# A change to a kernel

A Trainium2 kernel in raw Bass. Each change is traced through the code before it is run; then its result is given, and at the end why.

## The inputs

From the reference program:

~~~python
D_MODEL = 1024
BATCH = 1
SEQ = 512
DEPTH = 1
N_META = 16
BLOCK = 128
LEAD = BLOCK
FOX_HD = 64
FOX_HEADS = D_MODEL // FOX_HD
FOX_W = FOX_HEADS * FOX_HD
RET_HEADS = 4
RET_DK = D_MODEL // (2 * RET_HEADS)
RET_DV = 2 * RET_DK
RET_QK = RET_HEADS * RET_DK
RET_V = RET_HEADS * RET_DV
D_FF = ((8 * D_MODEL // 3 + 127) // 128) * 128
IN_SIZES = (FOX_W, FOX_W, FOX_W, FOX_HEADS, RET_QK, RET_QK, RET_V, RET_V, D_MODEL, D_MODEL)
N_IN = sum(IN_SIZES)
IN_SPLITS = [int(s) for s in np.cumsum(IN_SIZES)[:-1]]
EPS = 1e-6
GN_EPS = 1e-5
ROPE_BASE = 10000.0
FORGET_BIAS_INIT = 3.0
NEG = -1e30
_first_inputs = first_inputs
_narrow_inputs = first_inputs
CHUNK = 64
EPS_2 = 1e-5
N_BRANCH = 2
GMLP_BLOCK = 128
GMLP_WIDTH = 1024
GMLP_GROUPS = 8
GMLP_GDIM = GMLP_WIDTH // GMLP_GROUPS
SSM_INNER = 2 * D_MODEL
SSM_HEAD_DIM = 64
SSM_HEADS = SSM_INNER // SSM_HEAD_DIM
SSM_GROUPS = 4
SSM_HPG = SSM_HEADS // SSM_GROUPS
SSM_STATE = 128
SSM_CONV = 4
SSM_CHUNK = CHUNK
def setup_inputs(seed=0):
    out = dict(first_inputs(seed))
    for name, value in second_inputs(seed + 1).items():
        if name != "x":
            out[name + "_2"] = value
    for name, value in third_inputs(seed + 2).items():
        if name != "x":
            out[name + "_3"] = value
    return out
def setup_inputs(seed=0):
    import zlib
    import numpy as np
    out = dict(_drawn_inputs(seed))
    spreads = {}
    factors = {}
    for name, (base, spread) in spreads.items():
        noise = np.random.default_rng([zlib.crc32(name.encode()), seed]).standard_normal(out[name].shape)
        drawn = base * np.exp(spread * noise) if base else spread * noise
        out[name] = jnp.asarray(drawn.astype(out[name].dtype))
    for name, factor in factors.items():
        out[name] = (out[name] * factor).astype(out[name].dtype)
    return out
~~~

## The kernel

This version passes the check below. Parts that the changes do not touch are left out, as marked.

~~~python
from contextlib import ExitStack
import numpy as np
import concourse.bass as bass
from concourse import mybir
F32 = mybir.dt.float32
ALU = mybir.AluOpType
ACT = mybir.ActivationFunctionType
AX = mybir.AxisListType
P = 128
T = 512
META = 16
TM = T + META
HEAD_ROWS = 32
HALF = TM // 2
NT = T // P
D = 1024
KD = D // P
FF = 2816
KF = FF // P
WEIGHT_SLOTS = 4
# ... lines 21 to 23 left out
def cols(buf, start, width, rows=P, row0=0):
    if isinstance(start, int):
        return buf[row0:row0 + rows, start:start + width]
    return buf[row0:row0 + rows, bass.ds(start, width)]
def steps(eng, n, unroll):
    rounds = n // unroll
# ... lines 30 to 48 left out
    def take(self, total):
        entry = self.free.pop(0)
        signal = Signal(entry[0], entry[1])
        self.free.append([entry[0], entry[1] + total])
        return signal
class Chain:
    def __init__(self, eng, signal, before=0):
        self.eng, self.sem, self.before, self.n = eng, signal, before, 0
# ... lines 57 to 61 left out
class Product:
    def __init__(self, stream, weights, kt, slots, columns, width, ksplit=1):
        self.stream, self.kt, self.slots, self.columns, self.width, self.ksplit = stream, kt, slots, columns, width, ksplit
        self.view = weights.rearrange("(k p) n -> p k n", p=P)
        self.parts = len(columns(0))
        self.first = stream.slots_planned
# ... lines 68 to 77 left out
    def slot(self, u):
        s = self.slot_of(u)
        return self.stream.ring[:, s * SLOT:s * SLOT + self.kt * self.width].rearrange("p (k n) -> p k n", n=self.width)
# ... lines 81 to 92 left out
    def send_rest(self, eng):
        rounds = self.slots // WEIGHT_SLOTS
# ... lines 95 to 103 left out
    def wait_full(self, pe, i, u):
        s = self.slot_of(u)
        pe.wait_ge(self.stream.full[s], CREDIT + self.loads[s] + (i + 1) * 16 * self.parts)
    def done(self, group):
        return self.stream.used, CREDIT + self.first + (group + 1) * self.ksplit
class WeightStream:
    def __init__(self, nc, ctx):
        self.ring = ctx.enter_context(nc.sbuf_tensor("weight_ring", [P, WEIGHT_SLOTS * SLOT], F32))
        self.full = [ctx.enter_context(nc.semaphore(f"weight_slot_full_{s}")) for s in range(WEIGHT_SLOTS)]
        self.used = ctx.enter_context(nc.semaphore("weight_slots_used"))
        self.loads = [0] * WEIGHT_SLOTS
        self.slots_planned = 0
        self.plans = []
        self.at = 0
    def run(self, eng, ahead=True):
# ... lines 119 to 128 left out
class Kernel:
    def __init__(self, nc, ctx):
        self.nc = nc
        self.sems = Semaphores(nc, ctx, 40)
        self.stream = WeightStream(nc, ctx)
        self.ps = ctx.enter_context(nc.psum_tensor("psum", [P, 8 * T], F32))
        self.ctx = ctx
    def bank(self, b, width=T, rows=P, at=0):
        return self.ps[0:rows, b * T + at:b * T + at + width]
    def sb(self, ctx, name, width, rows=P):
        return ctx.enter_context(self.nc.sbuf_tensor(name, [rows, width], F32))
def halves(K, pair, ct, rows=P):
# ... lines 141 to 144 left out
def product_t(K, plan, src, stride, col_tiles, evacuated, meta=False, rows=P, banks=0):
    def program(pe):
        per = WEIGHT_SLOTS // plan.ksplit
        for i, k, u in steps(pe, plan.slots, WEIGHT_SLOTS):
            part, pair = u % plan.ksplit, (u // plan.ksplit) % 2
# ... lines 150 to 166 left out
def product_n(K, plan, src, stride, width, evacuated, meta=False):
    def program(pe):
        for i, k, u in steps(pe, plan.slots, WEIGHT_SLOTS):
            pair = u % 2
# ... lines 171 to 182 left out
            last.then_inc(K.stream.used, 1)
    return program
def rmsnorm_t(K, x, out, stride, gain, eps, meta=False):
# ... lines 186 to 189 left out
    with ExitStack() as ctx:
        r = K.sb(ctx, f"rms_scale_{nc.next_id()}", TM)
        block = ctx.enter_context(nc.Block())
        @block.scalar
        def _(act):
            for j in range(KD):
                c = slice(j * stride, j * stride + width)
                act.activation(out[:, c], x[:, c], ACT.Square).then_inc(squared.h, 1)
            act.wait_ge(*shifted(1))
            act.activation(r[:, 0:width], r[:, 0:width], ACT.Sqrt).then_inc(rooted.h, 1)
# ... lines 200 to 209 left out
        def _(dve):
            dve.wait_ge(*summed(1))
            dve.tensor_scalar(r[:, 0:width], K.ps[:, 0:width], 1.0 / D, eps, ALU.mult, ALU.add).then_inc(shifted.h, 1)
# ... lines 213 to 219 left out
def swiglu(K, u, stride, x, up, down, meta=False):
# ... lines 221 to 224 left out
    with ExitStack() as ctx:
        hidden = K.sb(ctx, f"ffn_hidden_{nc.next_id()}", KF * width)
        gated = K.sb(ctx, f"ffn_gate_{nc.next_id()}", 2 * width)
        block = ctx.enter_context(nc.Block())
        @block.sync
        def _(sync):
            K.stream.run(sync)
            K.stream.run(sync)
        @block.tensor
        def _(pe):
            product_t(K, up, u, stride, 2, [products], meta)(pe)
            pe.wait_ge(*products(up.groups))
            product_t(K, down, hidden, width, 1, [added], meta)(pe)
        @block.scalar
        def _(act):
            for i, k, s in steps(act, up.groups, WEIGHT_SLOTS):
                pair = s % 2
                act.wait_ge(*up.done(k))
                act.wait_ge(*products(k - 1))
                gate = gated[:, pair * width:(pair + 1) * width]
                if meta:
                    act.activation(split(gate), halves(K, pair, 0), ACT.Silu).then_inc(silus.h, 1)
                else:
                    act.activation(gate, K.bank(2 * pair), ACT.Silu).then_inc(silus.h, 1)
        @block.vector
        def _(dve):
            for i, k, s in steps(dve, up.groups, WEIGHT_SLOTS):
                pair = s % 2
# ... lines 253 to 259 left out
            for i, k, s in steps(dve, down.groups, WEIGHT_SLOTS):
                pair = s % 2
                dve.wait_ge(*down.done(k))
# ... lines 263 to 267 left out
def head_norm_t(K, tiles, tables, eps):
# ... lines 269 to 275 left out
    with ExitStack() as ctx:
# ... lines 277 to 280 left out
        block = ctx.enter_context(nc.Block())
# ... lines 282 to 284 left out
        def _(sync):
            sync.dma_start(gather[:, :], tables["head_gather"]).then_inc(landed.h, 16)
            sync.dma_start(scatter[:, :], tables["head_scatter"]).then_inc(landed.h, 16)
        @block.scalar
        def _(act):
            for k in range(0, n, 2):
                if k >= PLACES:
                    act.wait_ge(*summed(k - PLACES + 1))
                act.activation(square_of(k), tiles[k][0], ACT.Square).then_inc(squared[0].h, 1)
            act.wait_ge(*shifted(1))
            act.activation(r[:, 0:full], r[:, 0:full], ACT.Sqrt).then_inc(rooted.h, 1)
# ... lines 296 to 319 left out
        def _(dve):
            for k in range(1, n, 2):
                if k >= PLACES:
                    dve.wait_ge(*summed(k - PLACES + 1))
                dve.tensor_tensor(square_of(k), tiles[k][0], tiles[k][0], ALU.mult).then_inc(squared[1].h, 1)
            dve.wait_ge(*summed(n))
            dve.tensor_scalar(r[:, 0:full], K.ps[0:HEAD_ROWS, 0:full], 1.0 / 64, eps, ALU.mult, ALU.add).then_inc(shifted.h, 1)
# ... lines 327 to 336 left out
def load_vectors(K, rows):
    nc = K.nc
    total = sum(n for _, _, n in rows)
    tiles = -(-total // P)
    K.vectors = K.sb(K.ctx, "vector_columns", tiles * P)
    K.column = {}
    pieces, at = [], 0
    for name, src, n in rows:
        K.column[name] = at
        done = 0
# ... lines 347 to 354 left out
        block = ctx.enter_context(nc.Block())
        @block.sync
        def _(sync):
            sync.wait_ge(*cleared(1))
            for t, r, src, n in pieces:
                sync.dma_start(rows_sb[r:r + n, t * P:(t + 1) * P], src).then_inc(landed.h, 16)
        @block.tensor
        def _(pe):
            pe.wait_ge(*landed(16 * len(pieces)))
            for t in range(tiles):
                last = pe.transpose(K.bank(t // 4, P, P, (t % 4) * P), rows_sb[:, t * P:(t + 1) * P], K.ident[:, :])
            last.then_inc(turned.h, 1)
        @block.vector
        def _(dve):
            dve.memset(rows_sb[:, :], 0.0).then_inc(cleared.h, 1)
            dve.wait_ge(*turned(1))
            dve.tensor_copy(K.vectors[:, :], K.ps[:, 0:tiles * P])
def vector(K, name):
    return lambda j=0: cols(K.vectors, K.column[name] + j, 1)
def load_x(K, x, meta, buf, stride):
    nc = K.nc
    landed, turned, copied = K.sems.take(32), K.sems.take(KD), K.sems.take(KD)
    with ExitStack() as ctx:
        rows = K.sb(ctx, "x_rows", NT * D)
        meta_rows = K.sb(ctx, "meta_rows", D, META)
        block = ctx.enter_context(nc.Block())
        @block.sync
        def _(sync):
            sync.dma_start(rows[:, :].rearrange("p (t d) -> p t d", d=D), x.rearrange("(t p) d -> p t d", p=P))\
                .then_inc(landed.h, 16)
            sync.dma_start(meta_rows[:, :], meta).then_inc(landed.h, 16)
        @block.tensor
        def _(pe):
            pe.wait_ge(*landed(32))
            for j in range(KD):
                pe.wait_ge(*copied(j - 1))
                b = 2 * (j % 2)
                for t in range(NT):
                    pe.transpose(K.bank(b, P, P, t * P), rows[:, t * D + j * P:t * D + (j + 1) * P], K.ident[:, :])
                pe.transpose(K.bank(b + 1, META), meta_rows[:, j * P:(j + 1) * P], K.ident[0:META, 0:META])\
                    .then_inc(turned.h, 1)
        @block.vector
        def _(dve):
            for j in range(KD):
# ... lines 399 to 405 stand in the diff
        block = ctx.enter_context(nc.Block())
        @block.tensor
        def _(pe):
            for j in range(tiles):
# ... lines 410 to 416 stand in the diff
            for j in range(tiles):
                dve.wait_ge(*turned(j + 1))
                dve.tensor_copy(dst[:, j * T:(j + 1) * T], K.bank(j % 2)).then_inc(copied.h, 1)
def project_t(K, plan, src, stride, dst, dst_stride, meta=False, func=None, bias=None, rows=P, col_tiles=2,
              ring_follows=True):
    nc = K.nc
    read = K.sems.take(plan.groups)
    with ExitStack() as ctx:
        block = ctx.enter_context(nc.Block())
        @block.sync
        def _(sync):
            K.stream.run(sync, ring_follows)
        @block.tensor
        def _(pe):
            product_t(K, plan, src, stride, col_tiles, [read], meta, rows)(pe)
        @block.scalar
        def _(act):
            for i, k, u in steps(act, plan.groups, WEIGHT_SLOTS):
                pair = u % 2
                act.wait_ge(*plan.done(k))
# ... lines 437 to 445 left out
def project_n(K, plan, src, stride, dst, width, total, meta_dst=None, func=None):
    nc = K.nc
    read = K.sems.take(plan.groups)
    with ExitStack() as ctx:
        block = ctx.enter_context(nc.Block())
        @block.sync
        def _(sync):
            K.stream.run(sync)
        @block.tensor
        def _(pe):
            product_n(K, plan, src, stride, width, [read], meta_dst is not None)(pe)
        @block.scalar
        def _(act):
            for i, k, u in steps(act, plan.groups, WEIGHT_SLOTS):
                pair = u % 2
                act.wait_ge(*plan.done(k))
# ... lines 462 to 464 left out
                if meta_dst is not None:
                    last = act.activation(cols(meta_dst, k * width, width, META), K.bank(4 + pair, width, META), ACT.Copy)
                last.then_inc(read.h, 1)
def add_product(K, plan, src, stride, x, x_stride):
    nc = K.nc
    added = K.sems.take(plan.groups)
    with ExitStack() as ctx:
        block = ctx.enter_context(nc.Block())
        @block.sync
        def _(sync):
            K.stream.run(sync)
        @block.tensor
        def _(pe):
            product_t(K, plan, src, stride, 2, [added])(pe)
        @block.vector
        def _(dve):
            for i, k, u in steps(dve, plan.groups, WEIGHT_SLOTS):
                dve.wait_ge(*plan.done(k))
                for ct in range(2):
# ... lines 484 to 491 stand in the diff
        @block.sync
        def _(sync):
            K.stream.run(sync)
            K.stream.run(sync)
        @block.tensor
        def _(pe):
# ... lines 498 to 513 stand in the diff
                last.then_inc(weighed.h, 1)
                dve.wait_ge(*weighed(k + 1))
                dve.wait_ge(*first(plan_a.groups))
                for ct in range(2):
                    a, b = cols(gate_a, (k * 2 + ct) * T, T), cols(gate_b, (k * 2 + ct) * T, T)
                    last = dve.tensor_tensor(a, a, b, ALU.add)
                last.then_inc(summed.h, 1)
# ... lines 521 to 524 left out
def forget_sums(K, plan, u, bias, ncB):
# ... lines 526 to 529 left out
    H = FOX_HEADS
    with ExitStack() as ctx:
# ... lines 532 to 534 left out
        block = ctx.enter_context(nc.Block())
        @block.sync
        def _(sync):
            sync.dma_start(b[:, :], bias.rearrange("(h a) -> h a", a=1)).then_inc(bias_landed.h, 16)
            K.stream.run(sync)
# ... lines 540 to 550 left out
        def _(dve):
            chain = Chain(dve, own)
            dve.wait_ge(*plan.done(0))
# ... lines 554 to 556 left out
            chain(dve.tensor_scalar(z[:, 0:META], K.bank(1, META, H, HALF - META), b[:, 0:1], -1.0, ALU.add, ALU.mult))
# ... lines 558 to 563 left out
            for h in range(H):
                dve.wait_ge(*spread(h - 1))
                dve.tensor_scalar(row[:, (h % 2) * TM:(h % 2 + 1) * TM], sums[:, :], K.ident[0:H, h:h + 1], None, ALU.mult)\
                   .then_inc(picked.h, 1)
        @block.scalar
        def _(act):
            act.wait_ge(*own(4))
            act.activation(a[:, :], a[:, :], ACT.Exp).then_inc(act_own.h, 1)
            act.wait_ge(*act_own(1))
            act.activation(a[:, :], a[:, :], ACT.Ln, bias=1.0).then_inc(act_own.h, 1)
            for h in range(H):
# ... lines 575 to 593 stand in the diff
        stat = [K.sb(ctx, f"fox_stat_{a}", 4) for a in range(4)]
# ... lines 595 to 639 stand in the diff
                            .then_inc(weighed.h, 1)
        @block.vector
        def _(dve):
            with dve.Fori(0, rounds) as r:
                for s in range(n + 3):
                    if s < n:
                        a, h, i = S[s]
                        b, Ls, st = s % 2, L[s % 3], stat[s % 4]
                        w = META + (i + 1) * P
                        head = (r * ROUND + a) * 2 + h
                        chain = Chain(dve, score_steps, (r * n + s) * 3)
                        dve.wait_ge(*scored(r * n + s + 1))
                        dve.wait_ge(*turned(r * n + s - 2))
                        chain(dve.scalar_tensor_tensor(out=Ls[:, 0:w], in0=K.ps[:, score_at(b):score_at(b) + w],
                                                       scalar=64 ** -0.5, in1=cols(ncB, head * TM, w), op0=ALU.mult, op1=ALU.add))
                        diag = Ls[:, w - P:w]
                        chain(dve.tensor_tensor(diag, diag, K.causal[:, :], ALU.add))
                        chain(dve.tensor_reduce(st[:, 0:1], Ls[:, 0:w], AX.X, ALU.max, negate=True))
                    if s >= 3:
                        a, h, i = S[s - 3]
                        b, st = (s - 3) % 2, stat[(s - 3) % 4]
# ... lines 661 to 684 stand in the diff
def retention(K, q, k, v, v_meta, rg, y, tables):
    nc = K.nc
    H = RET_HEADS
    swapped, rotated, turned, scaled = K.sems.take(H), K.sems.take(H), K.sems.take(H), K.sems.take(H)
    scored, decayed, states, stated, out, normed, turned_y = (K.sems.take(H) for _ in range(7))
    own_n = 20
    own, rooted, gated = K.sems.take(H * own_n), K.sems.take(H), K.sems.take(H)
    loaded = K.sems.take(16 * 7)
    with ExitStack() as ctx:
# ... lines 694 to 698 left out
        qs, qx, t1 = K.sb(ctx, "ret_q", T), K.sb(ctx, "ret_q_xi", T), K.sb(ctx, "ret_tmp", TM)
        ks, kz = K.sb(ctx, "ret_k", TM), K.sb(ctx, "ret_k_zeta", T)
        kz_meta = K.sb(ctx, "ret_k_zeta_meta", P, META)
# ... lines 702 to 705 left out
        block = ctx.enter_context(nc.Block())
        @block.sync
        def _(sync):
            for dst, name in ((cos, "rope_cos"), (sin, "rope_sin"), (swap, "swap"), (decay, "decay"), (xi, "xi")):
                sync.dma_start(dst[:, :], tables[name]).then_inc(loaded.h, 16)
            sync.dma_start(zeta[:, 0:2 * H], tables["zeta"]).then_inc(loaded.h, 16)
            sync.dma_start(zeta[0:META, 2 * H:3 * H], tables["zeta_meta"]).then_inc(loaded.h, 16)
        @block.tensor
        def _(pe):
            pe.wait_ge(*loaded(16 * 7))
            with pe.Fori(0, H) as h:
# ... lines 717 to 724 left out
                pe.transpose(K.bank(2, P, META, P), ks[:, T:TM], K.ident[:, :]).then_inc(turned.h, 1)
# ... lines 726 to 728 left out
                last.then_inc(scored.h, 1)
# ... lines 730 to 758 left out
        def _(dve):
            dve.wait_ge(*loaded(16 * 7))
            with dve.Fori(0, H) as h:
# ... lines 762 to 774 left out
                dve.wait_ge(*scored(h + 1))
# ... lines 776 to 811 left out
def project_conv_t(K, plan, src, stride, dst, taps, name_w, name_b, tiles):
# ... lines 813 to 815 left out
    with ExitStack() as ctx:
# ... lines 817 to 819 left out
        def _(sync):
            K.stream.run(sync)
        @block_.tensor
        def _(pe):
            product_t(K, plan, src, stride, 2, [lambda k: convolved(k * per)])(pe)
        @block_.vector
        def _(dve):
            for i, k, u in steps(dve, plan.groups, WEIGHT_SLOTS):
                dve.wait_ge(*plan.done(k))
# ... lines 829 to 836 left out
        def _(act):
            for i, k, u in steps(act, plan.groups, WEIGHT_SLOTS):
                act.wait_ge(*convolved((k + 1) * per))
                for ct in range(2):
                    a = (u % 2) * 2 + ct
                    last = act.activation(cols(dst, (2 * k + ct) * T, T), acc[:, a * T:(a + 1) * T], ACT.Silu)
                last.then_inc(read.h, 1)
def conv_swiglu(K, u, stride, x, up, down, name_w, name_b, gate_first):
# ... lines 845 to 848 left out
    with ExitStack() as ctx:
# ... lines 850 to 853 left out
        def _(sync):
            K.stream.run(sync)
            K.stream.run(sync)
        @block_.tensor
        def _(pe):
            product_t(K, up, u, stride, 2, [lambda k: convolved(k * per)])(pe)
            pe.wait_ge(*products(up.groups))
            product_t(K, down, hidden, T, 1, [added])(pe)
        @block_.vector
        def _(dve):
            def multiply(k, pair):
                dve.wait_ge(*silus(k + 1))
                dve.tensor_tensor(cols(hidden, k * T, T), acc[:, pair * 2 * T:(pair * 2 + 1) * T],
                                  acc[:, (pair * 2 + 1) * T:(pair * 2 + 2) * T], ALU.mult).then_inc(products.h, 1)
            for i, k, s in steps(dve, up.groups, WEIGHT_SLOTS):
                pair = s % 2
                dve.wait_ge(*up.done(k))
# ... lines 871 to 878 left out
            for i, k, s in steps(dve, down.groups, WEIGHT_SLOTS):
                dve.wait_ge(*down.done(k))
# ... lines 881 to 883 left out
        def _(act):
            for i, k, s in steps(act, up.groups, WEIGHT_SLOTS):
                a = (s % 2) * 2
                act.wait_ge(*convolved((k + 1) * per))
                act.activation(acc[:, a * T:(a + 1) * T], acc[:, a * T:(a + 1) * T], ACT.Silu).then_inc(silus.h, 1)
def weigh(K, plan, src, gate, total=None):
    nc = K.nc
    weighed = K.sems.take(plan.groups)
    with ExitStack() as ctx:
        block_ = ctx.enter_context(nc.Block())
        @block_.sync
        def _(sync):
            K.stream.run(sync)
        @block_.tensor
        def _(pe):
            product_t(K, plan, src, T, 2, [weighed])(pe)
        @block_.vector
        def _(dve):
            for i, k, u in steps(dve, plan.groups, WEIGHT_SLOTS):
                dve.wait_ge(*plan.done(k))
# ... lines 904 to 913 left out
def spatial_gate(K, v, gu, ws, ln_w, ln_b, bs):
    nc = K.nc
    G = GMLP_GROUPS
# ... lines 917 to 919 left out
    with ExitStack() as ctx:
        w_rows, w_t = K.sb(ctx, "gmlp_w", G * P), K.sb(ctx, "gmlp_w_t", G * P)
        gain, bias, token_bias = (K.sb(ctx, f"gmlp_{n}", G * P) for n in ("gain", "bias", "token_bias"))
# ... lines 923 to 926 left out
        def _(sync):
            sync.dma_start(w_rows[:, :].rearrange("t (g s) -> t g s", s=P), ws.rearrange("g t s -> t g s")).then_inc(loaded.h, 16)
            for dst, src in ((gain, ln_w), (bias, ln_b), (token_bias, bs)):
                sync.dma_start(dst[:, :], src.rearrange("g n -> (g n)").partition_broadcast(P)).then_inc(loaded.h, 16)
# ... lines 931 to 944 left out
        def _(act):
            with act.Fori(0, G) as g:
                act.wait_ge(*own(g * own_n + 9))
                act.activation(rstd[:, :], rstd[:, :], ACT.Sqrt).then_inc(rooted.h, 1)
# ... lines 949 to 981 left out
def ssm_times(K, plan, u, dt_bias, a_log, acum, acum_n, dt_n, end_n, chunk_starts):
    nc = K.nc
    H = SSM_HEADS
# ... lines 985 to 991 left out
        def _(sync):
            sync.dma_start(small[:, 0:1], dt_bias.rearrange("(h a) -> h a", a=1)).then_inc(loaded.h, 16)
            sync.dma_start(small[:, 1:2], a_log.rearrange("(h a) -> h a", a=1)).then_inc(loaded.h, 16)
            sync.dma_start(starts[:, :], chunk_starts[0:H, :]).then_inc(loaded.h, 16)
            K.stream.run(sync)
# ... lines 997 to 1037 left out
def ssm_groups(K, bt, ct, bn, cbm, mask):
    nc = K.nc
    G = SSM_GROUPS
# ... lines 1041 to 1045 left out
        def _(sync):
            sync.dma_start(m[:, :], mask).then_inc(loaded.h, 16)
# ... lines 1048 to 1058 left out
        def _(act):
            for g in range(G):
                act.wait_ge(*turned(g + 1))
                act.activation(bn[:, g * T:(g + 1) * T], K.bank(g % 2), ACT.Copy).then_inc(copied.h, 1)
        @block_.vector
        def _(dve):
            dve.wait_ge(*loaded(16))
            for g in range(G):
                dve.wait_ge(*turned(g + 1))
                dve.tensor_tensor(cbm[:, g * T:(g + 1) * T].rearrange("p (c n) -> p c n", n=P),
                                  K.bank(2 + g % 2).rearrange("p (c n) -> p c n", n=P),
                                  m[:, :].unsqueeze(1).to_broadcast([P, NT, P]), ALU.mult).then_inc(masked.h, 1)
def ssm_scan(K, xs, z, bn, cbm, ct, acum, acum_n, dt_n, end_n, d_skip):
    nc = K.nc
    H, NP = SSM_HEADS, SSM_PAIRS
    (picked, staged, b_staged, spread, turned, exps, floored, decays, carried, aged, states, stated, weighted, out, summed, done) = \
        (K.sems.take(NP) for _ in range(16))
# ... lines 1076 to 1094 left out
        def _(sync):
            sync.dma_start(d_heads[:, :], d_skip.partition_broadcast(P)).then_inc(loaded.h, 16)
# ... lines 1097 to 1239 left out
        def _(sync):
            K.stream.ahead(sync)
# ... lines 1242 to 1271 left out
def second_block(K, d, tables, X, U, plans):
    V = lambda name: vector(K, name)
    H = SSM_HEADS
# ... lines 1275 to 1298 left out
        gate_b = K.sb(mix, "gate_b2", KD * T)
# ... lines 1300 to 1311 left out
        def _(sync):
            K.stream.run(sync)
        @block_.tensor
        def _(pe):
            product_t(K, plan, src, T, 2, [weighed])(pe)
# ... lines 1317 to 1324 left out
NSA_HEADS = 8
NSA_GROUPS = 2
CMP_BLOCK = 32
# ... lines 1328 to 1330 left out
BIAS_W = 3 * P + T
HEAD = 64
def distance_bias(K, rel_bias, onehot, flip, scratch, table):
    nc = K.nc
    H, L = NSA_HEADS, 2 * T
    N = H * BIAS_W // T
# ... lines 1337 to 1372 left out
def compress(K, kv, kc, vc, pos, w1, w2, b2, eps, gain):
    nc = K.nc
    G = NSA_GROUPS
# ... lines 1376 to 1378 left out
        K.sems.take(n) for n in (1, 1, 2, 2, 2, 1, 1, 1, 1, 1))
# ... lines 1380 to 1383 left out
        rows, post = K.sb(ctx, "cmp_pos_rows", 2 * P, CMP_BLOCK), K.sb(ctx, "cmp_pos", 2 * CMP_BLOCK)
# ... lines 1385 to 1461 left out
def nsa_attention(K, q, k, v, kc, vc, gates, bias, y):
    nc = K.nc
    PAIRS = NSA_HEADS // 2
    S = [(h, i, br) for h in range(2) for i in range(NT) for br in range(3)]
    n = len(S)
    q_staged, k_staged = K.sems.take(PAIRS), K.sems.take(PAIRS)
    scored, probs, turned, turned_copied, weighed = (K.sems.take(PAIRS * n) for _ in range(5))
    score_steps, out_steps = K.sems.take(PAIRS * n * 2), K.sems.take(PAIRS * n * 3)
    with ExitStack() as ctx:
        qs = K.sb(ctx, "nsa_q_pair", T)
        ks = [K.sb(ctx, "nsa_k_selected", T), K.sb(ctx, "nsa_k_window", T)]
        kcs, vcs = K.sb(ctx, "nsa_k_group_cmp", CMP), K.sb(ctx, "nsa_v_group_cmp", HEAD, CMP)
        L = [K.sb(ctx, f"nsa_scores_{a}", T) for a in range(3)]
        pt = [K.sb(ctx, f"nsa_probs_t_{a}", T) for a in range(2)]
# ... lines 1476 to 1533 left out
        def _(dve):
            with dve.Fori(0, PAIRS) as j:
                for s in range(n + 3):
# ... lines 1537 to 1551 left out
                    if s >= 3:
# ... lines 1553 to 1563 left out
                        else:
                            dst = acc[:, :] if br == 1 else cols(y, i * T + (j * 2 + h) * HEAD, HEAD)
                            chain(dve.scalar_tensor_tensor(out=dst, in0=o, scalar=scale, in1=acc[:, :], op0=ALU.mult, op1=ALU.add))
        @block_.scalar
        def _(act):
            with act.Fori(0, PAIRS) as j:
                act.wait_ge(*scored(j * n))
                act.activation(qs[:, :], cols(q, j * T, T), ACT.Copy).then_inc(q_staged.h, 1)
                for s in range(n + 2):
# ... lines 1573 to 1581 left out
                    if s < n:
                        Ls, w, st = L[s % 3], width(s), stat[s % 4]
# ... lines 1584 to 1588 left out
def rwkv_features(K, d, starts64, rw, A, R, B, C, ends, gate, bonus):
    nc = K.nc
    N = RWKV_TILES
# ... lines 1592 to 1594 left out
    V = lambda name: vector(K, name)
# ... lines 1596 to 1604 left out
        def _(sync):
            sync.dma_start(w2a2[0:64, :], d["w2_3"][0]).then_inc(loaded.h, 16)
            sync.dma_start(w2a2[64:P, :], d["a2_3"][0]).then_inc(loaded.h, 16)
            sync.dma_start(g2[:, :], d["g2_3"][0]).then_inc(loaded.h, 16)
            sync.dma_start(starts[:, :], starts64).then_inc(loaded.h, 16)
# ... lines 1610 to 1674 left out
def rwkv_scan(K, A, R, B, C, v, ends, masks, y):
    nc = K.nc
    N = RWKV_TILES
# ... lines 1678 to 1683 left out
    staged, staged_ar, done = K.sems.take(N), K.sems.take(N), K.sems.take(N)
# ... lines 1685 to 1688 left out
    with ExitStack() as ctx:
# ... lines 1690 to 1702 left out
        def spread(tiles, i, n=1, over=2 * NT):
# ... lines 1704 to 1709 left out
        def _(sync):
            sync.dma_start(m[:, :], masks).then_inc(loaded.h, 16)
        @block_.gpsimd
        def _(pool):
            with pool.Fori(0, N) as j:
                pool.wait_ge(*mm((j - 1) * PE_N + 7))
                pool.tensor_copy(b[:, :], cols(B, j * T, T))
                pool.tensor_copy(c_[:, :], cols(C, j * T, T))
                pool.tensor_copy(vs[:, :], cols(v, j * T, T)).then_inc(staged.h, 1)
        @block_.tensor
        def _(pe):
# ... lines 1721 to 1729 left out
            with pe.Fori(0, N) as j:
# ... lines 1731 to 1778 left out
                for n in range(CHUNKS):
                    c, o = n // 2, CHUNK * (n % 2)
                    S = states[n % 2]
# ... lines 1782 to 1811 left out
        def _(act):
            with act.Fori(0, N) as j:
                def copy(n, dst, src):
                    act.wait_ge(*mm(j * PE_N + n))
                    act.activation(dst, src, ACT.Copy).then_inc(acted.h, 1)
                act.wait_ge(*done(j))
# ... lines 1818 to 1824 left out
                act.activation(vn[:, :], K.bank(4), ACT.Copy).then_inc(acted.h, 1)
# ... lines 1826 to 1831 left out
        def _(dve):
            dve.wait_ge(*loaded(16))
            with dve.Fori(0, N) as j:
# ... lines 1835 to 1897 left out
                for n in range(CHUNKS):
                    o = CHUNK * (n % 2)
                    tok = slice(o, o + CHUNK)
                    S, S_next = states[n % 2], states[(n + 1) % 2]
# ... lines 1902 to 1915 left out
                dve.tensor_copy(cols(y, j * T, T), K.bank(2)).then_inc(done.h, 1)
def rwkv_output(K, y, bonus, gate, dst):
    nc = K.nc
    N = RWKV_TILES
    summed, own, acts = K.sems.take(2 * N), K.sems.take(8 * N), K.sems.take(2 * N)
    V = lambda name: vector(K, name)
# ... lines 1922 to 1933 left out
        def _(act):
            for t in range(N):
                act.wait_ge(*own(t * 8 + 1))
                act.activation(sq[:, :], y[:, t * T:(t + 1) * T], ACT.Square).then_inc(acts.h, 1)
                act.wait_ge(*own(t * 8 + 2))
                act.activation(r[:, :], r[:, :], ACT.Sqrt).then_inc(acts.h, 1)
# ... lines 1940 to 1955 left out
def third_block(K, d, tables, X, U, plans, scratch):
    V = lambda name: vector(K, name)
    rmsnorm_t(K, X, U, TM, V("norm1_g_3"), 1e-6)
    with ExitStack() as mix:
        mixed = K.sb(mix, "mixer_out", KD * T)
        with ExitStack() as nsa:
# ... lines 1962 to 1964 left out
            gates = K.sb(nsa, "nsa_gates", NT * 3 * NSA_HEADS)
# ... lines 1966 to 1974 left out
            bias = K.sb(nsa, "nsa_bias", NSA_HEADS * BIAS_W)
# ... lines 1976 to 2001 left out
        def _(sync):
            sync.dma_start(mask[:, :], seen).then_inc(loaded.h, 16)
        @block_.vector
        def _(dve):
            dve.wait_ge(*loaded(16))
            g = gates[:, 0:3 * NSA_HEADS:3]
            dve.tensor_scalar(g, g, mask[:, 0:1], None, ALU.mult)
def project_shift_t(K, plan, src, stride, dst):
    nc = K.nc
    taps, tiles = 2, 14
# ... lines 2012 to 2014 left out
    with ExitStack() as ctx:
        block_ = ctx.enter_context(nc.Block())
        @block_.sync
        def _(sync):
            K.stream.run(sync)
        @block_.tensor
        def _(pe):
            product_t(K, plan, src, stride, 2, [lambda k: shifted(k * per)])(pe)
        @block_.vector
        def _(dve):
# ... lines 2025 to 2028 left out
            for i, k, u in steps(dve, plan.groups, WEIGHT_SLOTS):
                dve.wait_ge(*plan.done(k))
                chain = Chain(dve, shifted, k * per)
                for ct in range(2):
                    t = 2 * k + ct
                    w = [vector(K, "rwkv_mix")(tiles + t), vector(K, "rwkv_mix")(t)]
                    dst_t = cols(dst, t * T, T)
                    bank = K.bank((u % 2) * 2 + ct)
                    chain(dve.tensor_scalar(dst_t, bank, w[0], None, ALU.mult))
                    dst_s = cols(dst, t * T + 1, T - 1)
# ... lines 2039 to 2041 left out
def twice(ap):
    return ap.rearrange("(a n) -> a n", a=1)
def first_block(K, d, tables, X, U, plans):
    nc = K.nc
    V = lambda name: vector(K, name)
    rmsnorm_t(K, X, U, TM, V("norm_ffn1"), 1e-6, meta=True)
# ... lines 2048 to 2060 stand in the diff
                project_n(K, plans["fox_v"], U, TM, v, 256, D, v_meta)
# ... lines 2062 to 2069 stand in the diff
            v, v_meta = K.sb(ret, "ret_v", NT * D), K.sb(ret, "ret_v_meta", D, META)
            project_t(K, plans["ret_q"], U, TM, q, T)
            project_t(K, plans["ret_k"], U, TM, k, TM, meta=True)
# ... lines 2073 to 2081 stand in the diff
def block(start, step=256, width=256):
    return lambda k: [(0, width, k * step + start)]
def pair(second):
    return lambda k: [(0, P, k * P), (P, P, k * P + second)]
def plan_weights(K, d):
    S, plans = K.stream, {}
    def add(name, weights, kt, slots, columns, width=256, ksplit=1):
        plans[name] = Product(S, weights, kt, slots, columns, width, ksplit)
    w = d["w_in"][0]
    add("ffn1_up", d["w_ffn1_in"][0], KD, KF, pair(FF))
    add("ffn1_down", d["w_ffn1_out"][0], KF // 2, 2 * KD, block(0, P, P), P, 2)
    add("fox_q", w, KD, 4, block(0))
# ... lines 2094 to 2104 stand in the diff
    add("ffn2_up", d["w_ffn2_in"][0], KD, KF, pair(FF))
    add("ffn2_down", d["w_ffn2_out"][0], KF // 2, 2 * KD, block(0, P, P), P, 2)
    w = d["w_in_2"][0]
    add("gate_a2", w, KD, 4, block(0))
    add("gmlp_u", w, KD, 4, block(2048))
    add("gmlp_v", w, KD, 4, block(3072))
    add("w_proj_a", d["w_proj_a_2"][0], KD, 4, block(0))
# ... lines 2112 to 2117 left out
    add("ffn_up2", d["ffn_w_up_2"][0], KD, KF, pair(FF))
# ... lines 2119 to 2129 left out
def write_t(K, buf, stride, out):
    nc = K.nc
    turned, copied, written = K.sems.take(KD), K.sems.take(KD), K.sems.take(16 * NT)
    with ExitStack() as ctx:
        rows = K.sb(ctx, f"out_rows_{nc.next_id()}", NT * D)
# ... lines 2135 to 2145 left out
        def _(dve):
            for n in range(2 * NT):
                dve.wait_ge(*turned(n + 1))
                dve.tensor_copy(rows[:, n * T:(n + 1) * T], K.bank(n % 2)).then_inc(copied.h, 1)
        @blk.sync
        def _(sync):
            for t in range(NT):
                sync.wait_ge(*copied(2 * t + 2))
                sync.dma_start(out[t * P:(t + 1) * P, :], rows[:, t * D:(t + 1) * D]).then_inc(written.h, 16)
            sync.wait_ge(*written(16 * NT))
def setup(K, tables):
    nc = K.nc
    K.ident = K.sb(K.ctx, "identity", P)
    K.ones = K.sb(K.ctx, "ones", P)
    K.head_ones = K.sb(K.ctx, "head_ones", P)
    K.causal = K.sb(K.ctx, "causal_mask", P)
    with ExitStack() as ctx:
        block_ = ctx.enter_context(nc.Block())
        @block_.vector
        def _(dve):
            dve.memset(K.ones[:, :], 1.0)
        @block_.gpsimd
        def _(pool):
            for h in K.sems.all + K.stream.full + [K.stream.used]:
                pool.sem_inc(h, CREDIT)
    landed = K.sems.take(16 * 3)
    with ExitStack() as ctx:
        block_ = ctx.enter_context(nc.Block())
        @block_.sync
        def _(sync):
            for dst, name in ((K.ident, "ident"), (K.head_ones, "head_ones"), (K.causal, "causal")):
                sync.dma_start(dst[:, :], tables[name]).then_inc(landed.h, 16)
            sync.wait_ge(*landed(16 * 3))
def three_blocks_kernel(nc, d, tables, scratch, out):
    with ExitStack() as ctx:
        K = Kernel(nc, ctx)
        setup(K, tables)
        plans = plan_weights(K, d)
        vec = []
        def add(name, ap, n, doubled=False):
            vec.append((name, ap, n))
# ... lines 2187 to 2211 left out
        U = K.sb(ctx, "normalized", KD * TM)
# ... lines 2213 to 2271 left out
~~~

## The check

Each version is built for the chip and then run in the instruction-level simulator with its race detector on. The run must end, and the outputs must be finite and agree with the reference within bounds. A version can fail by a data race, a semaphore race, a deadlock, NaN or inf, wrong values, a read of memory that it has not written, or a refusal by the build. The simulator fills memory that was never written with NaN and refuses most reads of bytes that still belong to an earlier tile.

## Change 1, to the kernel above

~~~diff
--- before.py
+++ after.py
@@ -399,7 +399,8 @@
                 dve.wait_ge(*turned(j + 1))
                 dve.tensor_copy(buf[:, j * stride:j * stride + TM], K.ps[:, 2 * (j % 2) * T:2 * (j % 2) * T + TM])\
                    .then_inc(copied.h, 1)
-def turn_tokens(K, src, dst, tiles):
+def turn_tokens(K, src, dst, tiles, place=None):
+    place = place or (lambda t, j: (t * tiles + j) * P)
     nc = K.nc
     turned, copied = K.sems.take(tiles), K.sems.take(tiles)
     with ExitStack() as ctx:
@@ -410,7 +411,7 @@
                 pe.wait_ge(*copied(j - 1))
                 for t in range(NT):
                     last = pe.transpose(K.bank(j % 2, P, P, t * P),
-                                        src[:, t * tiles * P + j * P:t * tiles * P + (j + 1) * P], K.ident[:, :])
+                                        src[:, place(t, j):place(t, j) + P], K.ident[:, :])
                 last.then_inc(turned.h, 1)
         @block.vector
         def _(dve):
@@ -484,8 +485,10 @@
                     x_t = cols(x, (k * 2 + ct) * x_stride, T)
                     last = dve.tensor_tensor(x_t, x_t, K.bank(2 * (u % 2) + ct), ALU.add)
                 last.then_inc(added.h, 1)
-def gated_sum(K, plan_a, src_a, plan_b, src_b, gate_a, gate_b):
-    nc = K.nc
+def gated_sum(K, plan_a, src_a, plan_b, src_b, gates, bias):
+    nc = K.nc
+    gate_a, gate_b = gates[:, 0:KD * T], gates[:, KD * T:2 * KD * T]
+    opened = K.sems.take(2 * KD)
     first, weighed, summed = K.sems.take(plan_a.groups), K.sems.take(plan_b.groups), K.sems.take(plan_b.groups)
     with ExitStack() as ctx:
         block = ctx.enter_context(nc.Block())
@@ -498,16 +501,23 @@
             product_t(K, plan_a, src_a, T, 2, [first])(pe)
             pe.wait_ge(*first(plan_a.groups))
             product_t(K, plan_b, src_b, T, 2, [weighed])(pe)
+        @block.scalar
+        def _(act):
+            for t in range(2 * KD):
+                g = gates[:, t * T:(t + 1) * T]
+                act.activation(g, g, ACT.Sigmoid, bias=bias(t)).then_inc(opened.h, 1)
         @block.vector
         def _(dve):
             for i, k, u in steps(dve, plan_a.groups, WEIGHT_SLOTS):
                 dve.wait_ge(*plan_a.done(k))
+                dve.wait_ge(*opened(2 * k + 2))
                 for ct in range(2):
                     g = cols(gate_a, (k * 2 + ct) * T, T)
                     last = dve.tensor_tensor(g, g, K.bank(2 * (u % 2) + ct), ALU.mult)
                 last.then_inc(first.h, 1)
             for i, k, u in steps(dve, plan_b.groups, WEIGHT_SLOTS):
                 dve.wait_ge(*plan_b.done(k))
+                dve.wait_ge(*opened(KD + 2 * k + 2))
                 for ct in range(2):
                     g = cols(gate_b, (k * 2 + ct) * T, T)
                     last = dve.tensor_tensor(g, g, K.bank(2 * (u % 2) + ct), ALU.mult)
@@ -575,19 +585,24 @@
                 act.wait_ge(*spread(h + 1))
                 b0 = 2 * (h % 2) * T
                 act.activation(ncB[:, h * TM:(h + 1) * TM], K.ps[:, b0:b0 + TM], ACT.Copy).then_inc(copied.h, 1)
-def fox_attention(K, q, k, v, v_meta, ncB, y):
+def fox_attention(K, q, k, v, v_meta, ncB, side, side_src, side_dst):
     nc = K.nc
     PAIRS = FOX_HEADS // 2
-    ROUND = 2
+    ROUND, QK_PLACES = 4, 2
     rounds = PAIRS // ROUND
     S = [(a, h, i) for a in range(ROUND) for h in range(2) for i in range(NT)]
     n = len(S)
+    PAIR_STEPS, SIDE_STEPS = n // ROUND, n // WEIGHT_SLOTS
+    HALF_SLOT = SIDE_STEPS // 2
+    SIDE_SHARES = [range(0, 3), range(3, 6), range(6, KD), ()]
+    assert side.slots == rounds * WEIGHT_SLOTS and HALF_SLOT == len(SIDE_SHARES)
+    side_first, side_read = K.sems.take(side.slots), K.sems.take(2 * side.slots)
     q_staged, k_staged = K.sems.take(PAIRS), K.sems.take(PAIRS)
     scored, probs, turned, turned_copied, weighed, out = (K.sems.take(rounds * n) for _ in range(6))
     score_steps, recips = K.sems.take(rounds * n * 3), K.sems.take(rounds * n)
     with ExitStack() as ctx:
-        qs = [K.sb(ctx, f"fox_q_{a}", T) for a in range(ROUND)]
-        ks = [K.sb(ctx, f"fox_k_{a}", TM) for a in range(ROUND)]
+        qs = [K.sb(ctx, f"fox_q_{a}", T) for a in range(QK_PLACES)]
+        ks = [K.sb(ctx, f"fox_k_{a}", TM) for a in range(QK_PLACES)]
         L = [K.sb(ctx, f"fox_scores_{a}", TM) for a in range(3)]
         pt = [K.sb(ctx, f"fox_probs_t_{a}", T) for a in range(2)]
         pt_meta = [K.sb(ctx, f"fox_probs_t_meta_{a}", P, META) for a in range(2)]
@@ -595,45 +610,62 @@
         block = ctx.enter_context(nc.Block())
         def score_at(b):
             return (2 * b + 1) * T - META
+        @block.sync
+        def _(sync):
+            K.stream.run(sync)
         @block.gpsimd
         def _(pool):
             with pool.Fori(0, rounds) as r:
                 for a in range(ROUND):
-                    pool.wait_ge(*scored(r * n - (ROUND - 1 - a) * (n // ROUND)))
-                    pool.tensor_copy(ks[a][:, :], cols(k, (r * ROUND + a) * TM, TM)).then_inc(k_staged.h, 1)
+                    pair = r * ROUND + a
+                    pool.wait_ge(*scored((pair - 1) * PAIR_STEPS))
+                    pool.tensor_copy(ks[a % QK_PLACES][:, :], cols(k, pair * TM, TM)).then_inc(k_staged.h, 1)
         @block.tensor
         def _(pe):
+            def side_step(r, s):
+                f, ct, part = s // SIDE_STEPS, s % SIDE_STEPS // HALF_SLOT, s % HALF_SLOT
+                if s % SIDE_STEPS == 0:
+                    side.wait_full(pe, r, f)
+                if part == 0:
+                    pe.wait_ge(*side_read(r * 2 * WEIGHT_SLOTS + s // HALF_SLOT))
+                for kt in SIDE_SHARES[part]:
+                    last = pe.matmul(K.bank(7), side.slot(f)[:, kt, ct * P:(ct + 1) * P], side_src[:, kt * TM:kt * TM + T],
+                                     start=kt == 0, stop=kt == KD - 1)
+                    if kt == KD - 1:
+                        last.then_inc(*((K.stream.used, 1) if ct else (side_first.h, 1)))
             with pe.Fori(0, rounds) as r:
                 for s in range(n + 3):
                     if s < n:
                         a, h, i = S[s]
                         b = s % 2
+                        q_a, k_a = qs[a % QK_PLACES], ks[a % QK_PLACES]
                         if h == 0 and i == 0:
                             pe.wait_ge(*q_staged(r * ROUND + a + 1))
                             pe.wait_ge(*k_staged(r * ROUND + a + 1))
                         pe.wait_ge(*score_steps((r * n + s - 2) * 3 + 1))
                         rows = slice(64 * h, 64 * h + 64)
-                        lhs = qs[a][rows, i * P:(i + 1) * P]
-                        pe.matmul(K.ps[:, score_at(b):score_at(b) + META], lhs, ks[a][rows, T:TM], start=True, stop=True)
-                        pe.matmul(K.bank(2 * b + 1, (i + 1) * P), lhs, ks[a][rows, 0:(i + 1) * P], start=True, stop=True)\
+                        lhs = q_a[rows, i * P:(i + 1) * P]
+                        pe.matmul(K.ps[:, score_at(b):score_at(b) + META], lhs, k_a[rows, T:TM], start=True, stop=True)
+                        pe.matmul(K.bank(2 * b + 1, (i + 1) * P), lhs, k_a[rows, 0:(i + 1) * P], start=True, stop=True)\
                             .then_inc(scored.h, 1)
+                        side_step(r, s)
                     if 2 <= s < n + 2:
                         done = s - 2
                         _, _, i = S[done]
-                        b, Ls = done % 2, L[done % 3]
+                        Ls = L[done % 3]
                         pe.wait_ge(*probs(r * n + done + 1))
-                        pe.wait_ge(*turned_copied(r * n + done - 1))
-                        pe.wait_ge(*out(r * n + done - 1))
-                        pe.transpose(K.bank(6 + b, P, META), Ls[:, 0:META], K.ident[:, :])
+                        pe.wait_ge(*turned_copied(r * n + done))
+                        pe.transpose(K.bank(5, P, META), Ls[:, 0:META], K.ident[:, :])
                         for t in range(i + 1):
-                            last = pe.transpose(K.bank(4 + b, P, P, t * P), Ls[:, META + t * P:META + (t + 1) * P], K.ident[:, :])
+                            last = pe.transpose(K.bank(4, P, P, t * P), Ls[:, META + t * P:META + (t + 1) * P], K.ident[:, :])
                         last.then_inc(turned.h, 1)
                     if s >= 3:
                         a, h, i = S[s - 3]
                         b = (s - 3) % 2
                         head = ((r * ROUND + a) * 2 + h) * 64
                         pe.wait_ge(*turned_copied(r * n + s - 2))
-                        o = K.bank(6 + b, 64, P, 128)
+                        pe.wait_ge(*out(r * n + s - 3))
+                        o = K.bank(6, 64)
                         for t in range(i + 1):
                             pe.matmul(o, pt[b][:, t * P:(t + 1) * P], cols(v, head + t * D, 64), start=t == 0, stop=False)
                         pe.matmul(o, pt_meta[b][:, :], cols(v_meta, head, 64, META), start=False, stop=True)\
@@ -661,24 +693,36 @@
                         dve.wait_ge(*weighed(r * n + s - 2))
                         dve.reciprocal(st[:, 2:3], st[:, 1:2]).then_inc(recips.h, 1)
                         dve.wait_ge(*recips(r * n + s - 2))
-                        dve.tensor_scalar(cols(y, ((r * ROUND + a) * 2 + h) * 64 + i * D, 64), K.bank(6 + b, 64, P, 128),
+                        dve.tensor_scalar(cols(q, (r * ROUND + a) * T + (i * P + h * 64), 64), K.bank(6, 64),
                                           st[:, 2:3], None, ALU.mult).then_inc(out.h, 1)
         @block.scalar
         def _(act):
             with act.Fori(0, rounds) as r:
-                for a in range(ROUND):
-                    act.wait_ge(*scored(r * n - (ROUND - 1 - a) * (n // ROUND)))
-                    act.activation(qs[a][:, :], cols(q, (r * ROUND + a) * T, T), ACT.Copy).then_inc(q_staged.h, 1)
+                def stage_q(a):
+                    pair = r * ROUND + a
+                    act.wait_ge(*scored((pair - 1) * PAIR_STEPS))
+                    act.activation(qs[a % QK_PLACES][:, :], cols(q, pair * T, T), ACT.Copy).then_inc(q_staged.h, 1)
+                def read_side(e):
+                    f, ct = e // 2, e % 2
+                    if ct:
+                        act.wait_ge(*side.done(r * WEIGHT_SLOTS + f))
+                    else:
+                        act.wait_ge(*side_first(r * WEIGHT_SLOTS + f + 1))
+                    act.activation(cols(side_dst, (r * 2 * WEIGHT_SLOTS + e) * T, T), K.bank(7), ACT.Copy).then_inc(side_read.h, 1)
+                stage_q(0)
                 for s in range(n + 2):
                     if s >= 2:
                         _, _, i = S[s - 2]
                         b = (s - 2) % 2
                         act.wait_ge(*turned(r * n + s - 1))
                         act.wait_ge(*weighed(r * n + s - 3))
-                        act.activation(pt_meta[b][:, :], K.bank(6 + b, P, META), ACT.Copy)
-                        act.activation(pt[b][:, 0:(i + 1) * P], K.bank(4 + b, (i + 1) * P), ACT.Copy).then_inc(turned_copied.h, 1)
+                        act.activation(pt_meta[b][:, :], K.bank(5, P, META), ACT.Copy)
+                        act.activation(pt[b][:, 0:(i + 1) * P], K.bank(4, (i + 1) * P), ACT.Copy).then_inc(turned_copied.h, 1)
+                    if s < n and s % HALF_SLOT == HALF_SLOT - 1:
+                        read_side(s // HALF_SLOT)
                     if s < n:
-                        _, _, i = S[s]
+                        if s % PAIR_STEPS == 2 and s // PAIR_STEPS + 1 < ROUND:
+                            stage_q(s // PAIR_STEPS + 1)
                         Ls, w, st = L[s % 3], META + (S[s][2] + 1) * P, stat[s % 4]
                         act.wait_ge(*score_steps((r * n + s) * 3 + 3))
                         act.activation(Ls[:, 0:w], Ls[:, 0:w], ACT.Exp, bias=st[:, 0:1], accum_out=st[:, 1:2]).then_inc(probs.h, 1)
@@ -2048,13 +2092,13 @@
     swiglu(K, U, TM, X, plans["ffn1_up"], plans["ffn1_down"], meta=True)
     rmsnorm_t(K, X, U, TM, V("norm_mix"), 1e-6, meta=True)
     with ExitStack() as mix:
-        ya = K.sb(mix, "fox_y_t", KD * T)
+        q = ya = K.sb(mix, "fox_q_then_y_t", KD * T)
+        gates = K.sb(mix, "mix_gates", 2 * KD * T)
         with ExitStack() as fox:
             v = K.sb(fox, "fox_v", NT * D)
             v_meta = K.sb(fox, "fox_v_meta", D, META)
-            y = K.sb(fox, "fox_y", NT * D)
             with ExitStack() as qk:
-                q, k = K.sb(qk, "fox_q", KD * T), K.sb(qk, "fox_k", KD * TM)
+                k = K.sb(qk, "fox_k", KD * TM)
                 ncB = K.sb(qk, "fox_forget", FOX_HEADS * TM)
                 project_t(K, plans["fox_q"], U, TM, q, T)
                 project_t(K, plans["fox_k"], U, TM, k, TM, meta=True)
@@ -2062,8 +2106,8 @@
                 forget_sums(K, plans["fox_f"], U, d["b_forget"][0], ncB)
                 head_norm_t(K, [(q[:, t * T:(t + 1) * T], V("fox_q_norm")(0), False) for t in range(KD)]
                             + [(k[:, t * TM:(t + 1) * TM], V("fox_k_norm")(0), True) for t in range(KD)], tables, 1e-6)
-                fox_attention(K, q, k, v, v_meta, ncB, y)
-            turn_tokens(K, y, ya, KD)
+                fox_attention(K, q, k, v, v_meta, ncB, plans["gates1"], U, gates)
+            turn_tokens(K, q, ya, KD, lambda t, j: j * T + t * P)
         yb = K.sb(mix, "ret_y_t", KD * T)
         with ExitStack() as ret:
             q, k = K.sb(ret, "ret_q_t", RET_HEADS * T), K.sb(ret, "ret_k_t", RET_HEADS * TM)
@@ -2073,9 +2117,7 @@
             project_n(K, plans["ret_v"], U, TM, v, 256, D, v_meta)
             project_t(K, plans["ret_g"], U, TM, yb, T, func=ACT.Silu)
             retention(K, q, k, v, v_meta, yb, yb, tables)
-        gates = K.sb(mix, "mix_gates", 2 * KD * T)
-        project_t(K, plans["gates1"], U, TM, gates, T, func=ACT.Sigmoid, bias=V("b_gate"))
-        gated_sum(K, plans["w_o_fox"], ya, plans["w_o_ret"], yb, gates[:, 0:KD * T], gates[:, KD * T:2 * KD * T])
+        gated_sum(K, plans["w_o_fox"], ya, plans["w_o_ret"], yb, gates, V("b_gate"))
         add_product(K, plans["w_out1"], gates, T, X, TM)
     rmsnorm_t(K, X, U, TM, V("norm_ffn2"), 1e-6)
     swiglu(K, U, TM, X, plans["ffn2_up"], plans["ffn2_down"])
@@ -2094,11 +2136,11 @@
     add("fox_k", w, KD, 4, block(1024))
     add("fox_v", w, KD, 4, block(2048))
     add("fox_f", w, KD, 1, block(3072, 0, FOX_HEADS), FOX_HEADS)
+    add("gates1", w, KD, 8, block(6160))
     add("ret_q", w, KD, 2, block(3088))
     add("ret_k", w, KD, 2, block(3600))
     add("ret_v", w, KD, 4, block(4112))
     add("ret_g", w, KD, 4, block(5136))
-    add("gates1", w, KD, 8, block(6160))
     add("w_o_fox", d["w_o_fox"][0], KD, 4, block(0))
     add("w_o_ret", d["w_o_ret"][0], KD, 4, block(0))
     add("w_out1", d["w_out"][0], KD, 4, block(0))
~~~

### Trace

1. The hunks, in order.
- `turn_tokens`: new `place` index; banks 0 and 1.
- `gated_sum`: ACT now applies the sigmoid to 16 tiles of `gates` in place; new semaphore `opened`.
- `fox_attention` signature and setup: `ROUND` 4, `QK_PLACES` 2, new `side_first` and `side_read`.
- Staging of `qs`/`ks` moves to pair-based waits.
- PE: `side_step` into bank 7. Transposes move to banks 4 and 5, output to bank 6.
- DVE: output goes to `q`.
- ACT: `stage_q`, `read_side`.
- `first_block`: `q = ya`, `gates` is allocated early, `y` is dropped.
- `plan_weights`: `gates1` comes right after `fox_f`.

2. `turn_tokens(K, q, ya, ...)` has source and destination in one buffer. Does a copy destroy an unread tile? For j=0 the reads are columns 0, 128, 256, 384 (+128) and the copy writes 0:512 after `turned(1)`. For j=3 it reads and writes 1536:2048. For j=7 it reads and writes 3584:4096. Each tile is read only by its own transposes, and those have completed before the copy. `copied(j - 1)` protects the two banks. The in-place turn holds.

3. Layout. DVE writes `(r*ROUND+a)*T + (i*P + h*64)`, width 64. Pair 5, i=2, h=1 gives 2560+256+64. Transposing block t=i of tile j=pair gives feature rows h*64.. and token columns i*128.., which is the transposed layout of feature tile j. Eight writes of 64 fill all 512 columns, so no stale q column survives.

4. Does DVE overwrite q before it is staged? For one pair: ACT copies q to `qs` and increments `q_staged`; PE waits `q_staged(pair+1)` and increments `scored`; DVE waits `scored`, and writes the tile three steps later. The scores read only the copy. The order is closed for both h=0 and h=1.

5. Staging reuse. n=32, rounds=2, `PAIR_STEPS`=8. Pair p takes place p%2, last read by pair p-2, whose last score makes `scored` (p-1)*8. The wait is exactly `(pair - 1) * PAIR_STEPS`. Pair 0 waits -8; the old code's first wait, 0-(1)*(16//2), is also -8, so the credit covers it. Pair 4 waits 24: pair 2's steps are 16..23, so it is right. `stage_q` calls: a=0 at the start, then s=2, 10, 18 give a=1, 2, 3. The total is 8, which equals `PAIRS`.

6. Side constants: `SIDE_STEPS`=8, `HALF_SLOT`=4, shares 4 long, `side.slots` 8 = 2*4, so the assert holds. Step s gives f=s//8 and ct=(s%8)//4, and the kt ranges 0..2, 3..5, 6..7 cover all eight. `start` at kt=0 and `stop` at kt=7. Increments: `side_first` 8, `used` 8, `side_read` 16, all equal to what was taken or planned.

7. Bank 7. PE at s=4e waits `side_read(r*8+e)`, meaning every earlier read is finished. For r=0, e=0 that is 0; for r=1, e=0 it is 8, met by ACT at s=31 of round 0. ACT at s=4e+3 waits `side_first(r*4+f+1)` or `side.done(r*4+f)`, both raised at PE step 4e+2. The accumulation stays open while other banks are written; the Trainium skill's page on PSUM says `first_mm` clears only the bank it writes, so the partial sum survives.

8. Can `read_side` deadlock? ACT at s=4e+3 has just waited for `turned` of item s-2, issued in PE iteration s, after the side matmuls of s-1. So the values come without further help. PE iteration s+1 needs that read, and ACT performs it before its next exp; its other waits need PE work only up to iteration s. `wait_full` for slot f in round 1 needs the DMA after round 0's slot f is used, at s=8f+6. No cycle appears.

9. Single-buffered banks 4/5. PE before item `done` waits `turned_copied(r*n+done)`, so all earlier copies have finished. That wait needs ACT iteration s-1, which needs PE iteration s-1. Bank 6: `out(r*n+s-3)` means all earlier items were read, by DVE iteration s-1. Banks in use are 0 to 3 for scores, 4 and 5 for ACT, 6 for DVE and 7 for ACT. No two engines meet in one bank unordered.

10. Round boundary with n=32, and 32%3=2. Item 0 of round 1 uses `L[0]`, last used by item 30, while `turned(30)` covers only items 0..29. Is this a race? DVE has already waited `weighed(32)` at s=34 of round 0, which PE reaches only after transposing item 31. That closes it. `pt[0]` in round 1 waits `weighed(31)`, covering item 30. `stat` has 32%4=0 and the `b` parity is even.

11. Weight stream. Run order is fox_q, fox_k, fox_v, fox_f, the side, ret_q, and the plan order now matches. `head_norm_t` shows no stream run. `done` uses `first`, set in plan order. The bodies of `send_rest` and `run` are left out, but the printed calls use them as `project_t` does. Side operand: `side.slot(f)[:, kt, ct*P..]` is 128x128 and `U[:, kt*TM:+512]` is one bank wide. Output tile r*8+e equals 2*slot+ct, the order in which `bias(t)` is applied.

12. `gated_sum`: sigmoid(g+bias) follows a Copy of the raw product. Multiplication k waits `opened(2k+2)` or `opened(8+2k+2)`: at k=0 they are 2 and 10, at k=3 they are 8 and 16, covering tiles 2k and 2k+1. All 16 gate tiles were written in the earlier block, and the buffer lives in `mix`.

13. Space in the fox scope, in bytes. Before: 16384*4 (ya, v, y, q) + 4096 + 16896 + 33792 = 120320. After: 16384*2 + 32768 + 4096 + 16896 + 33792 = 120320. Locals keep two `qs` and two `ks`. The retention scope grows by 32768 for `gates`, to 102656 before its locals, about 17 KB below the fox figure. Its locals are partly left out, so the total cannot be formed; nothing printed shows an overflow.

14. Weighing. No fault was found on any schedule. The riskiest new access is DVE writing attention output over `q`, closed by `act.activation(qs[a % QK_PLACES]...)` with `q_staged` and then `scored`. Next comes bank 7, closed by `pe.wait_ge(*side_read(...))`. What remains open is the unseen retention space and the hidden stream code. The forecast is a pass.

Verdict before the run: it passes the check (chance of passing: 85 in 100).

### Result

The version passed the check.

## Why change 1 passed

A near version deadlocked:

~~~text
DeadlockException: Deadlock detected!
simulate(): machine quiescent with 14 timeline(s) still parked — deadlock:
  Core 0: PE waits for ACT, ACT waits for SP, SP waits for PE.
  The program has branches, so an instruction said to be still to come may never run.
  Core 0: PE is stuck at I-2185 (Matmult, kernel.py:632): stage_signal_39 (Sem139) is 64 and must be >= 65. ACT I-4361 (Activation, kernel.py:711) would add 1, but comes 5 instructions after I-4344, where ACT is stuck; 83 more instructions would add to it.
[cut]
~~~

From that version to this one:

~~~diff
--- before.py
+++ after.py
@@ -595,5 +595,6 @@
     PAIR_STEPS, SIDE_STEPS = n // ROUND, n // WEIGHT_SLOTS
     HALF_SLOT = SIDE_STEPS // 2
-    assert side.slots == rounds * WEIGHT_SLOTS and 2 * HALF_SLOT * 2 == 2 * KD
+    SIDE_SHARES = [range(0, 3), range(3, 6), range(6, KD), ()]
+    assert side.slots == rounds * WEIGHT_SLOTS and HALF_SLOT == len(SIDE_SHARES)
     side_first, side_read = K.sems.take(side.slots), K.sems.take(2 * side.slots)
     q_staged, k_staged = K.sems.take(PAIRS), K.sems.take(PAIRS)
@@ -623,15 +624,14 @@
         def _(pe):
             def side_step(r, s):
-                f, part = s // SIDE_STEPS, s % SIDE_STEPS
-                ct, first = part // HALF_SLOT, part % HALF_SLOT * 2
+                f, ct, part = s // SIDE_STEPS, s % SIDE_STEPS // HALF_SLOT, s % HALF_SLOT
+                if s % SIDE_STEPS == 0:
+                    side.wait_full(pe, r, f)
                 if part == 0:
-                    side.wait_full(pe, r, f)
-                if first == 0:
                     pe.wait_ge(*side_read(r * 2 * WEIGHT_SLOTS + s // HALF_SLOT))
-                for kt in (first, first + 1):
+                for kt in SIDE_SHARES[part]:
                     last = pe.matmul(K.bank(7), side.slot(f)[:, kt, ct * P:(ct + 1) * P], side_src[:, kt * TM:kt * TM + T],
                                      start=kt == 0, stop=kt == KD - 1)
-                if first + 2 == KD:
-                    last.then_inc(*((K.stream.used, 1) if ct else (side_first.h, 1)))
+                    if kt == KD - 1:
+                        last.then_inc(*((K.stream.used, 1) if ct else (side_first.h, 1)))
             with pe.Fori(0, rounds) as r:
                 for s in range(n + 3):
@@ -719,6 +719,6 @@
                         act.activation(pt_meta[b][:, :], K.bank(5, P, META), ACT.Copy)
                         act.activation(pt[b][:, 0:(i + 1) * P], K.bank(4, (i + 1) * P), ACT.Copy).then_inc(turned_copied.h, 1)
-                    if s >= HALF_SLOT and s % HALF_SLOT == 0:
-                        read_side(s // HALF_SLOT - 1)
+                    if s < n and s % HALF_SLOT == HALF_SLOT - 1:
+                        read_side(s // HALF_SLOT)
                     if s < n:
                         if s % PAIR_STEPS == 2 and s // PAIR_STEPS + 1 < ROUND:
~~~

The risky place is the PE–ACT cycle around bank 7. PE at step 4e+4 waits until `side_read` counts product e. The near version spread each product over four steps of two matmuls, ending at 4e+3, and ACT read it only at step 4e+4, after `act.wait_ge(*turned(r * n + s - 1))`. PE issues the transposes that raise that value in iteration 4e+4, but after `side_step`, where it is already waiting. Each waits for the other.

The message fits. PE is stuck on a Matmult, by position the side matmul behind the `side_read` wait. The missing ACT activation comes 5 instructions after the one where ACT is stuck, likely `pt_meta`'s copy behind `turned`. The message routes ACT's wait through SP; the cut text does not show why.

Here `SIDE_SHARES` ends the product at part 2, step 4e+2, leaves part 3 empty, and `s % HALF_SLOT == HALF_SLOT - 1` moves the read to 4e+3. That read needs `turned` only from PE iteration 4e+3, which has no `side_read` wait. The count then stands before PE's wait at 4e+4; the last read falls at s=31. The rule, from the code: an engine must not wait for a signal whose producer needs later work of that engine's own queue.

On a chip. No chip run of this version is shown, and a pass in the simulator leaves that open.

The trace in hindsight. The forecast was right. Step 8 decided it, with step 7's numbers: matmuls end at 4e+2, ACT reads at 4e+3, PE waits at 4e+4, and ACT's other waits need PE work only up to iteration s. Step 14 ranks the write over `q` as riskiest and bank 7 second; the near run shows that the bank 7 handshake was where it broke. Steps 11 and 13 rested on left-out lines (`run`, `send_rest`, the retention locals); the pass settles both for build and simulator: the stream order works and the space suffices.

To carry over. When a side product is woven into a pipelined loop with one PSUM bank, write down for each iteration which of PE's instructions the reader's preceding waits need, and check that none stands behind PE's own wait for that read.
